# A change to a kernel

A Trainium2 kernel in raw Bass. Each change is traced through the code before it is run; then its result is given, and at the end why.

## The inputs

From the reference program:

~~~python
D_MODEL = 1024
BATCH = 1
SEQ = 1024
DEPTH = 1
DEC_BATCH = 8
DEC_SEQ = 16
PAST_LEN = 256
CHUNK = 64
N_MEM = 256
D_MIX = D_MODEL
D_RWKV = D_MIX // 2
RWKV_HEAD = 64
RWKV_HEADS = D_RWKV // RWKV_HEAD
W_LORA = 64
A_LORA = 64
G_LORA = 128
C_RWKV = 3 * D_RWKV + W_LORA + A_LORA + G_LORA
D_DIFF = D_MIX - D_RWKV
DIFF_HEADS = 4
DIFF_V = D_DIFF // DIFF_HEADS
DIFF_QK = DIFF_V // 2
C_DIFF_QK = DIFF_HEADS * 2 * DIFF_QK
C_DIFF = 2 * C_DIFF_QK + D_DIFF
C_IN = C_RWKV + C_DIFF
MEM_HEADS = 4
MEM_HEAD = D_MODEL // MEM_HEADS
N_GROUPS = 4
EXPERTS_PER_GROUP = 8
N_EXPERTS = N_GROUPS * EXPERTS_PER_GROUP
TOP_K = 2
D_EXPERT = D_MODEL // 2
MOE_BLOCK = 128
Q_BLOCK = 128
DEEPNORM_ALPHA = (2.0 * DEPTH) ** 0.25
DEEPNORM_BETA = (8.0 * DEPTH) ** -0.25
LN_EPS = 1e-5
RMS_EPS = 1e-5
RWKV_GN_EPS = 64e-5
NEG_INF = -1e30
kernel_name = 'hybrid_rwkv7_diffattn_hmoe_stream'
~~~

The reference program's inputs, by name, type and shape:

~~~text
x_prompt: float32 [1, 1024, 1024]
x_sample: float32 [8, 16, 1024]
mem_prompt: float32 [1, 256, 1024]
cache_diff_k: float32 [1, 8, 4, 256, 128]
cache_diff_v: float32 [1, 8, 4, 256, 128]
cache_mem_k: float32 [1, 8, 256, 1024]
cache_mem_v: float32 [1, 8, 256, 1024]
state_rwkv: float32 [1, 8, 8, 64, 64]
state_shift: float32 [1, 8, 1, 1792]
w_in: float32 [1, 1024, 3328]
rwkv_mu: float32 [1, 1792]
rwkv_w0: float32 [1, 512]
rwkv_w2: float32 [1, 64, 512]
rwkv_a0: float32 [1, 512]
rwkv_a2: float32 [1, 64, 512]
rwkv_g2: float32 [1, 128, 512]
rwkv_k_k: float32 [1, 512]
rwkv_k_a: float32 [1, 512]
rwkv_r_k: float32 [1, 8, 64]
rwkv_ln_w: float32 [1, 512]
rwkv_ln_b: float32 [1, 512]
diff_lq1: float32 [1, 64]
diff_lk1: float32 [1, 64]
diff_lq2: float32 [1, 64]
diff_lk2: float32 [1, 64]
diff_subln: float32 [1, 128]
w_out: float32 [1, 1024, 1024]
ln1_g: float32 [1, 1024]
ln1_b: float32 [1, 1024]
mem_wq: float32 [1, 1024, 1024]
mem_wk: float32 [1, 1024, 1024]
mem_wv: float32 [1, 1024, 1024]
mem_wo: float32 [1, 1024, 1024]
ln2_g: float32 [1, 1024]
ln2_b: float32 [1, 1024]
moe_w_group: float32 [1, 1024, 4]
moe_b_group: float32 [1, 4]
moe_w_expert: float32 [1, 1024, 32]
moe_b_expert: float32 [1, 32]
moe_w1: float32 [1, 32, 1024, 512]
moe_w3: float32 [1, 32, 1024, 512]
moe_w2: float32 [1, 32, 512, 1024]
ln3_g: float32 [1, 1024]
ln3_b: float32 [1, 1024]
~~~

## The kernel

This version passes the check below. Parts that the changes do not touch are left out, as marked.

~~~python
from contextlib import ExitStack
import concourse.bass as bass
from concourse import mybir
F32 = mybir.dt.float32
I32 = mybir.dt.int32
U32 = mybir.dt.uint32
ALU = mybir.AluOpType
ACT = mybir.ActivationFunctionType
AX = mybir.AxisListType
ds = bass.ds
P = 128
D = 1024
KT = D // P
SEQ = 1024
PT = SEQ // P
DB, DS = 8, 16
T = SEQ + DB * DS
NT = T // P
# ... lines 19 to 25 left out
N_MEM = 256
NEG = -1e30
LAM_INIT = 0.2
ALPHA = 2.0 ** 0.25
LN_EPS = 1e-5
HALF = 512
def attention_heads(nc, xT, mixT, ident, io):
    c = ExitStack()
    with c:
        def sb(name, shape, dt=F32):
            return c.enter_context(nc.sbuf_tensor(name, shape, dt))
        sems = []
        def sem(name):
            sems.append(c.enter_context(nc.semaphore(name)))
            return sems[-1]
        wh = sb("w_head", [P, KT, 3, P])
        qT = sb("qT", [P, T + DS])
# ... lines 43 to 47 left out
        S = sb("scores", [P, 2, 2, SEQ])
        at = sb("attn", [P, 2, SEQ])
# ... lines 50 to 81 left out
        def _(sp):
# ... lines 83 to 86 left out
            with sp.Fori(0, HEADS) as h:
                sp.wait_ge(proj_done, 1 + h)
                for n in range(3):
                    sp.dma_start(wh[:, :, n, :], io["w_in_diff"][:, :, n, ds(h * P, P)]).then_inc(w_in_, 16)
# ... lines 91 to 98 left out
                sp.dma_start(io["out_diff_k_prompt"][ds(h, 1), :, :].rearrange("o (t p) d -> p (o t) d", p=P),
                             ktok[:, 0:PT, :]).then_inc(kv_out, 16)
                sp.dma_start(io["out_diff_v_prompt"][ds(h, 1), :, :].rearrange("o (t p) d -> p (o t) d", p=P),
                             v[:, 0:PT, :]).then_inc(kv_out, 16)
                sp.dma_start(io["out_diff_k_sample"][ds(h, 1), :, :].rearrange("o p d -> p (o d)"),
                             ktok[:, PT, :]).then_inc(kv_out, 16)
                sp.dma_start(io["out_diff_v_sample"][ds(h, 1), :, :].rearrange("o p d -> p (o d)"),
                             v[:, PT, :]).then_inc(kv_out, 16)
# ... lines 107 to 158 left out
                def link(ins):
                    at_link[0] += 1
                    ins.then_inc(dvec, 1)
                    dve.wait_ge(dvec, CHAIN * h + SETUP + at_link[0])
# ... lines 163 to 204 left out
        def _(act):
# ... lines 206 to 208 left out
            with act.Fori(0, HEADS) as h:
# ... lines 210 to 216 left out
                for n in range(3):
                    nc.scalar.copy(qT[:, CH * n:CH * n + CH], bank()[:, 0:CH]).then_inc(pj_evac, 1)
# ... lines 219 to 248 left out
                dst = mixT[:, ds(4 + h, 1), SEQ:T].rearrange("p o (b i) -> p (o b) i", i=DS)
                nc.scalar.activation(dst, src, ACT.Copy, scale=sub[:, 0:1]).then_inc(pj_evac, 1)
# ... lines 251 to 345 left out
XW = 1 + SEQ + DB * (DS + 1)
TW = DB * (DS + 1)
DECAY = 0.6065306597126334
def rwkv_projection(nc, xT, pool_dmas, pa_d, io):
    with ExitStack() as c:
        def sb(name, shape, dt=F32):
            return c.enter_context(nc.sbuf_tensor(name, shape, dt))
        sems = []
        def sem(name):
            sems.append(c.enter_context(nc.semaphore(name)))
            return sems[-1]
# ... lines 357 to 380 left out
        def _(pool):
            nc.gpsimd.memset(row[:, :, 0:1], 0.0).then_inc(zero, 1)
            pool.dma_start(shift[:], io["shiftT"]).then_inc(s_in, 16)
            with pool.Fori(0, NB // 2) as i:
                for b in range(2):
                    pool.wait_ge(full, 1 + 6 * i)
                    pool.dma_start(w[:, b, :, :].rearrange("p k (o n) -> p k o n", o=1),
                                 io["w_in_rwkv"][:, :, ds(2 * i + b, 1), :]).then_inc(w_got[b], 16)
        @block.scalar
        def _(act):
            act.nop().then_inc(row_ready, 1)
            act.wait_ge(s_in, 16)
            with act.Fori(0, NB // 2) as i:
                for b in range(2):
                    act.wait_ge(row_out, 16 + 32 * i)
                    for q, (c0, n) in enumerate(GROUPS):
# ... lines 397 to 399 left out
                        else:
                            dst = row[:, b, 1 + SEQ:XW].rearrange("p (b i) -> p b i", i=DS + 1)
                            src = ps[:, 3 * b + q, 0:n].rearrange("p (b i) -> p b i", i=DS)
                            nc.scalar.copy(dst[:, :, 1:DS + 1], src).then_inc(copied, 1)
# ... lines 404 to 422 left out
def rwkv(nc, mixT, ident, pa_d, io):
    with ExitStack() as c:
        def sb(name, shape, dt=F32):
            return c.enter_context(nc.sbuf_tensor(name, shape, dt))
        sems = []
        def sem(name):
            sems.append(c.enter_context(nc.semaphore(name)))
            return sems[-1]
# ... lines 431 to 494 left out
        o_mm, o_copied = of_group("o_ready"), of_group("o_copied")
# ... lines 496 to 509 left out
        def first(t):
            return isinstance(t, int) and t == 0
# ... lines 512 to 515 left out
        def each_tile(eng, front, solve, tail):
            front(0, 0, 0)
            solve(0, 0, 0)
            with eng.Fori(0, (PT - 2) // 2) as i:
                solve(2 * i + 1, 1, 0)
                solve(2 * i + 2, 0, 0)
            solve(PT - 1, 1, 0)
            solve(PT, 0, 1)
            tail(PT, 0)
        @block.sync
        def _(sp):
# ... lines 527 to 535 left out
            with sp.Fori(0, PT) as t:
                sp.wait_ge(x_used, 1 + t)
                sp.dma_start(x[:, :, 0:P + 1], pa_d[:, :, ds(P * t, P + 1)]).then_inc(x_got, 16)
            sp.wait_ge(x_used, 1 + PT)
            sp.dma_start(x[:, :, :], pa_d[:, :, 1 + SEQ:XW]).then_inc(x_got, 16)
            for g in range(2):
                sp.wait_ge(st_new[g], 2 * PT)
            sp.dma_start(io["out_state_prompt"], St[:, 0, :, :]).then_inc(st_out, 16)
            for g in range(2):
                sp.wait_ge(st_new[g], 2 * PT + 2)
# ... lines 546 to 605 left out
        FCH, VCH, TCH = 21, 2, 11
        @block.vector
        def _(dve):
            def chain(signal, before):
                at = [0]
                def link(ins):
                    at[0] += 1
                    ins.then_inc(signal, 1)
                    dve.wait_ge(signal, before + at[0])
# ... lines 615 to 786 left out
            def front(t, u, sample):
                shift(t, sample)
                lora_sums(t)
                channel_values(t, u, sample)
# ... lines 791 to 797 left out
        def _(act):
# ... lines 799 to 820 left out
            def output(t):
                act.wait_ge(o_tr, t + 1)
                nc.scalar.copy(mixT[:, 0:4, ds(P * t, P)], g4(ps[:, 3, :])).then_inc(o_mix, 1)
# ... lines 824 to 832 left out
            def solve(t, u, sample):
# ... lines 834 to 858 left out
                if sample:
                    for g in range(2):
                        act.wait_ge(o_mm[g], t + 1)
# ... lines 862 to 865 left out
                else:
                    for g in range(2):
                        act.wait_ge(o_mm[g], t + 1)
# ... lines 869 to 871 left out
            def front(t, u, sample):
                lora_inputs(t, u)
                rates(t)
                norm_roots(t)
                token_values(t, u)
# ... lines 877 to 880 left out
            each_tile(act, front, solve, tail)
        @block.tensor
        def _(pe):
            def lora(t, u):
                pe.wait_ge(lora_in, t + 1)
                if not isinstance(t, int) or t > 1:
# ... lines 887 to 897 left out
            def turns(t, u):
                pe.wait_ge(ch_ready, t + 1)
                for n in range(4):
                    if n >= 2:
                        pe.wait_ge(tr_copied, 4 * t + n - 1)
                    for q in range(4):
                        src = (beta[:, u, q, :], kap[:, u, q, :], kr[:, u, q, 0, :], sh[:, 8 + q, :])[n]
                        mm = nc.tensor.transpose(ps[:, (7, 3)[n % 2], P * q:P * q + P], src, ident[:])
# ... lines 906 to 911 left out
            def turn_output(t):
                pe.wait_ge(o_fin, t + 1)
                for q in range(4):
                    mm = nc.tensor.transpose(ps[:, 3, P * q:P * q + P],
                                             o[:, 2 * q:2 * q + 2, :].rearrange("p h k -> p (h k)"), ident[:])
# ... lines 917 to 935 left out
            def solve(t, u, sample):
                pe.wait_ge(tr_copied, 4 * t + 4)
                for g in range(2):
                    if not first(t):
# ... lines 940 to 947 left out
                for g in range(2):
                    pe.wait_ge(x0[g], t + 1)
                    for h in range(4):
                        mm = nc.tensor.transpose(ps[:, 4 * g + 1, P * h:P * h + P], XT[:, g, h, :], ident[:])
                    mm.then_inc(x_mm[g], 1)
                level(t, 1, sample)
                if not first(t):
                    bonus_and_gate(t - 1, 1 - u)
                level(t, 2, sample)
                if not first(t):
# ... lines 958 to 999 left out
                if not sample:
# ... lines 1001 to 1008 left out
                    for g in range(2):
# ... lines 1010 to 1022 left out
                        mm.then_inc(o_mm[g], 1)
# ... lines 1024 to 1029 left out
                else:
                    for q in range(4):
# ... lines 1032 to 1034 left out
                        for hf in range(2):
# ... lines 1036 to 1044 left out
                            if h == 3:
                                mm.then_inc(o_mm[g], 1)
# ... lines 1047 to 1059 left out
                        pe.wait_ge(st_new[g], 2 * PT + q % 2 + 1)
            def front(t, u, sample):
                lora(t, u)
                norms(t)
                turns(t, u)
# ... lines 1065 to 1072 left out
            each_tile(pe, front, solve, tail)
    return sems
FFN = 512
EXPERTS = 32
# ... lines 1077 to 1081 left out
LOGITS = GROUPS4 + EXPERTS
MH = 4
MSCALE = 1.0 / 16.0
def mix_and_norm(nc, mixT, h1_d, io):
    with ExitStack() as c:
        def sb(name, shape, dt=F32):
            return c.enter_context(nc.sbuf_tensor(name, shape, dt))
        def sem(name):
            return c.enter_context(nc.semaphore(name))
        w = sb("w_out", [P, KT, D])
        g, b = sb("ln1_g", [P, D]), sb("ln1_b", [P, D])
        ms = sb("mix_tile", [P, 3, KT, P])
        x = sb("x_tile", [P, 3, D])
        r = sb("residual", [P, 3, D])
        st = sb("ln_stats", [P, 3, 16])
        bn = sb("bn_stats", [P, 2, 6])
        ps = c.enter_context(nc.psum_tensor("ps_mix", [P, 3, D], F32))
# ... lines 1099 to 1107 left out
        def _(sp):
# ... lines 1109 to 1111 left out
            sp.dma_start(g[:], io["ln1_g"].broadcast_to([P, D])).then_inc(cin, 16)
            sp.dma_start(b[:], io["ln1_b"].broadcast_to([P, D])).then_inc(cin, 16)
            with sp.Fori(0, 3) as i:
                for u in range(3):
                    sp.wait_ge(normed, 1 + 3 * i)
                    sp.dma_start(x[:, u, :], io["x"][ds(3 * P * i + P * u, P), :]).then_inc(x_got[u], 16)
                for u in range(3):
                    sp.wait_ge(h_ready, 3 * i + u + 1)
                    sp.dma_start(h1_d[ds(3 * P * i + P * u, P), :], r[:, u, :]).then_inc(stored[u], 16)
# ... lines 1121 to 1123 left out
        def _(pool):
            pool.wait_ge(cin, 32)
            with pool.Fori(0, 3) as i:
                for u in range(3):
                    pool.wait_ge(mm_done, 1 + 3 * i)
                    nc.gpsimd.tensor_copy(ms[:, u, :, :], mixT[:, :, ds(3 * P * i + P * u, P)]).then_inc(staged, 1)
# ... lines 1130 to 1135 left out
        def _(pe):
            pe.nop().then_inc(mm_done, 1)
            pe.wait_ge(w_got, 16)
            with pe.Fori(0, 3) as i:
                for u in range(3):
                    pe.wait_ge(staged, 3 * i + u + 1)
                    pe.wait_ge(normed, 1 + 3 * i)
                    for n in range(2):
                        for k in range(KT):
                            mm = nc.tensor.matmul(ps[:, u, HALF * n:HALF * n + HALF], ms[:, u, k, :],
                                                  w[:, k, HALF * n:HALF * n + HALF], start=k == 0, stop=k == KT - 1)
                    mm.then_inc(mm_done, 1)
        @block.scalar
        def _(act):
            with act.Fori(0, 3) as i:
# ... lines 1151 to 1154 left out
        def _(dve):
            dve.nop().then_inc(normed, 1)
            with dve.Fori(0, 3) as i:
                at = [0]
                def link(ins):
                    at[0] += 1
                    ins.then_inc(ch, 1)
                    dve.wait_ge(ch, 15 * i + at[0])
                for u in range(3):
                    dve.wait_ge(x_got[u], 16 * i + 16)
                    dve.wait_ge(mm_done, 1 + 3 * i + u + 1)
                    dve.wait_ge(stored[u], 16 * i + 16)
                    link(nc.vector.scalar_tensor_tensor(r[:, u, :], x[:, u, :], ALPHA, ps[:, u, :], ALU.mult, ALU.add))
                    for n in range(2):
                        ins = nc.vector.bn_stats(bn[:, n, :], r[:, u, HALF * n:HALF * n + HALF])
                    link(ins)
                    dve.nop().then_inc(aggr_begun, 1)
                    link(nc.vector.bn_aggr(st[:, u, 0:2], bn[:].rearrange("p n s -> p (n s)")))
                    link(nc.vector.tensor_scalar(st[:, u, 2:3], st[:, u, 1:2], LN_EPS, None, ALU.add))
                    dve.nop().then_inc(var, 1)
                    dve.wait_ge(root, 3 * i + u + 1)
                    link(nc.vector.reciprocal(st[:, u, 4:5], st[:, u, 3:4]))
                    nc.vector.tensor_scalar(r[:, u, :], r[:, u, :], st[:, u, 0:1], st[:, u, 4:5], ALU.subtract,
                                            ALU.mult).then_inc(normed, 1)
def memory_and_router(nc, ident, L, h1_d, h2_d, io):
    with ExitStack() as c:
        def sb(name, shape, dt=F32):
# ... lines 1182 to 1200 stand in the diff
        pT = c.enter_context(nc.psum_tensor("pT", [P, D], F32))
        pM = c.enter_context(nc.psum_tensor("pM", [P, D], F32))
        pS = c.enter_context(nc.psum_tensor("pS", [P, 2 * D], F32))
        kv_done, kv_copied, kv_out = sem("mem_product"), sem("mem_copied"), sem("mem_stored")
        kv_in, w_in_ = sem("mem_weights_in"), sem("attention_weights_in")
        with nc.Block() as block:
            @block.sync
            def _(sp):
                for k in range(4):
                    sp.dma_start(S[:, 512 * k:512 * k + 512].rearrange("p (a t) -> p a t", a=2),
                                 io["memT"][:, 2 * k:2 * k + 2, :]).then_inc(kv_in, 16)
                sp.dma_start(wq[:], io["mem_wk"]).then_inc(kv_in, 16)
                sp.dma_start(wo[:], io["mem_wv"]).then_inc(kv_in, 16)
                sp.dma_start(g[:], io["ln2_g"].broadcast_to([P, D])).then_inc(w_in_, 16)
                sp.dma_start(b[:], io["ln2_b"].broadcast_to([P, D])).then_inc(w_in_, 16)
                sp.dma_start(wr[:, :, 0:GROUPS4], io["w_group"]).then_inc(w_in_, 16)
                sp.dma_start(wr[:, :, GROUPS4:LOGITS], io["w_expert"]).then_inc(w_in_, 16)
                sp.wait_ge(kv_copied, 4)
                sp.dma_start(io["out_mem_k"], cv[:, 0, :, :]).then_inc(kv_out, 16)
# ... lines 1220 to 1222 left out
                sp.dma_start(wq[:], io["mem_wq"]).then_inc(w_in_, 16)
# ... lines 1224 to 1227 left out
            def _(pe):
                pe.wait_ge(kv_in, 96)
                mT = S[:].rearrange("p (k t) -> p k t", k=KT)
                for n in range(8):
                    wgt, m, h = (wq, wo)[n // 4], n // 2 % 2, n % 2
                    if n >= 2:
                        pe.wait_ge(kv_copied, n - 1)
                    for k in range(KT):
                        mm = nc.tensor.matmul(pM[:, HALF * (n % 2):HALF * (n % 2) + HALF], mT[:, k, P * m:P * m + P],
                                              wgt[:, k, HALF * h:HALF * h + HALF], start=k == 0, stop=k == KT - 1)
                    mm.then_inc(kv_done, 1)
                pe.wait_ge(kv_copied, 4)
                for n in range(4):
                    for j in range(4):
                        kt, m = (4 * n + j) // 2, j % 2
                        mm = nc.tensor.transpose(pS[:, HALF * n + P * j:HALF * n + P * j + P],
                                                 cv[:, 0, m, P * kt:P * kt + P], ident[:])
                    mm.then_inc(kv_done, 1)
            @block.scalar
            def _(act):
                for n in range(8):
                    m, h = n // 2 % 2, n % 2
                    act.wait_ge(kv_done, n + 1)
                    dst = (cv[:, 0, m, HALF * h:HALF * h + HALF], mv[:, m, HALF * h:HALF * h + HALF])[n // 4]
                    nc.scalar.copy(dst, pM[:, HALF * (n % 2):HALF * (n % 2) + HALF]).then_inc(kv_copied, 1)
                for n in range(4):
                    act.wait_ge(kv_done, 9 + n)
# ... lines 1255 to 1301 stand in the diff
                pool.wait_ge(normed, t + 1)
                nc.gpsimd.tensor_tensor(r[:], r[:], g[:], ALU.mult).then_inc(scaled, 1)
                pool.wait_ge(scaled, t + 1)
# ... lines 1305 to 1369 stand in the diff
                pe.wait_ge(o_c, t + 1)
                for n in range(2):
                    for k in range(KT):
# ... lines 1373 to 1390 stand in the diff
                for n in range(2):
# ... lines 1392 to 1429 stand in the diff
                link(nc.vector.tensor_reduce(st[:, 0, 0:parts], pS[:, 0:w].rearrange("p (h m) -> p h m", m=N_MEM),
                                             AX.X, ALU.max))
                link(nc.vector.tensor_scalar(st[:, 1, 0:parts], st[:, 0, 0:parts], -MSCALE, None, ALU.mult))
                dve.nop().then_inc(s_max, 1)
                dve.wait_ge(s_exp, t + 1)
                link(nc.vector.reciprocal(st[:, 0, 0:parts], st[:, 2, 0:parts]))
                for h in range(parts):
# ... lines 1437 to 1447 stand in the diff
                dve.nop().then_inc(aggr_begun, 1)
                link(nc.vector.bn_aggr(st[:, 3, 0:2], bn[:].rearrange("p n s -> p (n s)")))
                link(nc.vector.tensor_scalar(st[:, 3, 2:3], st[:, 3, 1:2], LN_EPS, None, ALU.add))
                dve.nop().then_inc(var, 1)
                dve.wait_ge(root, t + 1)
# ... lines 1453 to 1467 stand in the diff
            return c.enter_context(nc.sbuf_tensor(name, shape, dt))
        def sem(name):
            return c.enter_context(nc.semaphore(name))
        bias = sb("router_bias", [P, LOGITS])
        gl, eg = sb("group_logits", [P, NT, 4]), sb("group_hot", [P, NT, 4])
        gt, io4 = sb("group_tmp", [P, NT, 4]), sb("iota_4", [P, 4])
        el, tmp, pos = sb("expert_logits", [P, NT, EXPERTS]), sb("expert_tmp", [P, NT, EXPERTS]), sb(
            "positions", [P, NT, EXPERTS])
        oh = sb("expert_hot", [P, 2, NT, EXPERTS])
        both = sb("both_hot", [P, NT, EXPERTS])
        io32, ioi = sb("iota_32", [P, EXPERTS]), sb("iota_int", [P, MAX_BLOCKS + 2], I32)
        s = sb("route_scalars", [P, 10, NT])
        m2 = sb("slots_float", [P, 2, NT])
        upper, ones = sb("strict_upper", [P, P]), sb("all_ones", [P, P])
        cnt, cnti = sb("expert_counts", [P, 6, EXPERTS]), sb("expert_counts_int", [P, EXPERTS], I32)
        cmp_ = sb("block_compare", [P, MAX_BLOCKS + 2, EXPERTS])
        iob, be = sb("iota_blocks", [P, MAX_BLOCKS + 2]), sb("block_expert_float", [P, MAX_BLOCKS + 2])
        tok = sb("token_numbers", [P, NT], I32)
        pair = sb("slot_values", [P, 2, NT, 3], I32)
# ... lines 1487 to 1496 left out
        def _(sp):
            sp.dma_start(bias[:, 0:4], io["b_group"].broadcast_to([P, 4])).then_inc(b_in, 16)
            sp.dma_start(bias[:, 4:LOGITS], io["b_expert"].broadcast_to([P, EXPERTS])).then_inc(b_in, 16)
# ... lines 1500 to 1503 left out
        def _(pool):
            nc.gpsimd.iota(ioi[:], pattern=[[1, W]], base=0, channel_multiplier=0).then_inc(io_done, 1)
            nc.gpsimd.iota(tok[:], pattern=[[P, NT]], base=0, channel_multiplier=1).then_inc(io_done, 1)
# ... lines 1507 to 1516 left out
            for t in range(NT):
# ... lines 1518 to 1521 left out
            pool.wait_ge(scat, 16 * 2 * NT)
        @block.tensor
        def _(pe):
# ... lines 1525 to 1527 left out
            nc.tensor.matmul(pr[:, 0:NT * EXPERTS], upper[:], flat, start=True, stop=True)
            nc.tensor.matmul(pc[:, 0:NT * EXPERTS], ones[:], flat, start=True, stop=True).then_inc(ranks, 1)
# ... lines 1530 to 1535 left out
        def _(dve):
            n = [0]
            def link(ins):
                n[0] += 1
                ins.then_inc(ch, 1)
                dve.wait_ge(ch, n[0])
            V = nc.vector
            def across(vec, k):
                return vec.rearrange("p (t o) -> p t o", o=1).broadcast_to([P, NT, k])
            def over(row, k):
                return row.rearrange("p (o k) -> p o k", o=1).broadcast_to([P, NT, k])
# ... lines 1547 to 1558 left out
            link(V.tensor_tensor(gl[:], L[:, :, 0:4], over(bias[:, 0:4], 4), ALU.add))
            link(V.tensor_tensor(el[:], L[:, :, 4:LOGITS], over(bias[:, 4:LOGITS], EXPERTS), ALU.add))
            first_of_max(gl[:], eg[:], gt[:], io4[:], 4, s[:, 0, :], s[:, 1, :])
            link(V.tensor_tensor(gt[:], gl[:], across(s[:, 0, :], 4), ALU.subtract))
            hot8 = eg[:].rearrange("p t (g o) -> p (t g) o", o=1).broadcast_to([P, NT * 4, PER_GROUP])
# ... lines 1564 to 1582 left out
            link(V.tensor_copy(pos[:].rearrange("p t e -> p (t e)"), pr[:, 0:NT * EXPERTS]))
            link(V.tensor_copy(cnt[:, 0, :], pc[:, 0:EXPERTS]))
            for t in range(1, NT):
# ... lines 1586 to 1614 left out
def experts(nc, ident, rt, pool_dmas, h2_d, y_d, io):
    with ExitStack() as c:
        def sb(name, shape, dt=F32):
            return c.enter_context(nc.sbuf_tensor(name, shape, dt))
        def sem(name):
            return c.enter_context(nc.semaphore(name))
        w1, w3, w2 = sb("w1", [P, 2, KT, FFN]), sb("w3", [P, 2, KT, FFN]), sb("w2", [P, 2, FFN // P, D])
        tk, gt = sb("slots_to_gather", [P, 2, 3], I32), sb("slots_to_scatter", [P, 2, 3], I32)
        xg = sb("gathered", [P, 2, D])
        xT = sb("gathered_T", [P, 2, KT, P])
        sg, hb, hT = sb("sigmoid", [P, 2, FFN]), sb("hidden", [P, 2, FFN]), sb("hidden_T", [P, 2, FFN // P, P])
        y = sb("expert_out", [P, 2, D])
        pT = c.enter_context(nc.psum_tensor("pT2", [P, 2, HALF], F32))
# ... lines 1628 to 1635 left out
        turned, xT_c, h_mm, sig, hid, h_turned, hT_c, y_mm, y_c, ch = (sem(n) for n in (
# ... lines 1637 to 1640 left out
        def passes(eng):
            return eng.value_load(rt["pairs"][0:1, 0:1], min_val=1, max_val=(MAX_BLOCKS + 1) // 2)
        @block.sync
        def _(sp):
            with sp.Fori(0, passes(sp)) as i:
                for u in range(2):
                    e = sp.value_load(rt["block_expert"][0:1, ds(2 * i + u, 1)], min_val=0, max_val=EXPERTS - 1)
                    sp.wait_ge(h_mm, 2 * i + u + 1)
                    sp.dma_start(w1[:, u, :, :].rearrange("p k (o n) -> p o k n", o=1),
                                 io["moe_w1"][:, ds(e, 1), :, :]).then_inc(w13_in[u], 16)
                    sp.dma_start(w3[:, u, :, :].rearrange("p k (o n) -> p o k n", o=1),
                                 io["moe_w3"][:, ds(e, 1), :, :]).then_inc(w13_in[u], 16)
                    sp.wait_ge(y_mm, 2 * i + u + 1)
                    sp.dma_start(w2[:, u, :, :].rearrange("p k (o n) -> p o k n", o=1),
                                 io["moe_w2"][:, ds(e, 1), :, :]).then_inc(w2_in[u], 16)
                for u in range(2):
                    sp.wait_ge(y_free, 1 + 2 * i)
                    sp.dma_start(gt[:, u, :], io["slots"][ds(2 * P * i + P * u, P), :]).then_inc(gt_in[u], 16)
        @block.gpsimd
        def _(pool):
            def gather(i, u):
                pool.dma_start(tk[:, u, :], io["slots"][ds(2 * P * i + P * u, P), :]).then_inc(tk_in[u], 16)
                pool.wait_ge(tk_in[u], 16 * i + 16)
                pool.nop().then_inc(gather_begun, 1)
                nc.gpsimd.indirect_dma_start(
                    out=xg[:, u, :], out_offset=None, in_=h2_d,
# ... lines 1667 to 1671 left out
            with pool.Fori(0, n) as i:
# ... lines 1673 to 1689 left out
        def _(pe):
# ... lines 1691 to 1693 left out
            with pe.Fori(0, passes(pe)) as i:
                def hidden(u):
                    pe.wait_ge(xg_in[u], 16 * i + 16)
                    for z in range(2):
                        pe.wait_ge(xT_c, 1 + 4 * i + 2 * u + z)
                        for k in range(4):
                            c0 = P * (4 * z + k)
                            mm = nc.tensor.transpose(pT[:, 0, P * k:P * k + P], xg[:, u, c0:c0 + P], ident[:])
# ... lines 1702 to 1705 left out
                    for z, w in enumerate((w1, w3)):
                        for k in range(KT):
                            mm = nc.tensor.matmul(pH[:, u, z, :], xT[:, u, k, :], w[:, u, k, :], start=k == 0,
                                                  stop=k == KT - 1)
                    mm.then_inc(h_mm, 1)
                def output(u):
                    pe.wait_ge(hid, 1 + 2 * i + u + 1)
                    pe.wait_ge(hT_c, 1 + 2 * i + u)
                    for k in range(4):
                        mm = nc.tensor.transpose(pT[:, 1, P * k:P * k + P], hb[:, u, P * k:P * k + P], ident[:])
                    mm.then_inc(h_turned, 1)
                    pe.wait_ge(hT_c, 1 + 2 * i + u + 1)
                    pe.wait_ge(w2_in[u], 16 * i + 16)
                    pe.wait_ge(y_c, 1 + 2 * i + u)
                    for z in range(2):
                        for k in range(4):
                            mm = nc.tensor.matmul(pY[:, z, :], hT[:, u, k, :], w2[:, u, k, HALF * z:HALF * z + HALF],
# ... lines 1723 to 1729 left out
        def _(act):
            for s in (xT_c, hT_c):
                act.nop().then_inc(s, 1)
            with act.Fori(0, passes(act)) as i:
                def rows(u):
                    for z in range(2):
                        act.wait_ge(turned, 1 + 4 * i + 2 * u + z + 1)
                        nc.scalar.copy(xT[:, u, 4 * z:4 * z + 4, :].rearrange("p k t -> p (k t)"),
                                       pT[:, 0, :]).then_inc(xT_c, 1)
# ... lines 1739 to 1745 left out
                for u in range(2):
                    act.wait_ge(h_turned, 2 * i + u + 1)
                    nc.scalar.copy(hT[:, u, :, :].rearrange("p k t -> p (k t)"), pT[:, 1, :]).then_inc(hT_c, 1)
        @block.vector
        def _(dve):
            for s in (hid, y_c):
                dve.nop().then_inc(s, 1)
            with dve.Fori(0, passes(dve)) as i:
# ... lines 1754 to 1764 left out
def combine(nc, h2_d, y_d, io):
    with ExitStack() as c:
        def sb(name, shape, dt=F32):
            return c.enter_context(nc.sbuf_tensor(name, shape, dt))
        def sem(name):
            return c.enter_context(nc.semaphore(name))
        g, b = sb("ln3_g", [P, D]), sb("ln3_b", [P, D])
        h, r = sb("h2_rows", [P, 3, D]), sb("out_rows", [P, 3, D])
        ya = sb("expert_rows", [P, 3, 2, D])
        st, bn = sb("ln3_stats", [P, 3, 16]), sb("bn_stats3", [P, 2, 6])
        cin = sem("ln3_in")
        h_in = [sem(f"h2_in_{u}") for u in range(3)]
# ... lines 1777 to 1783 left out
        def _(sp):
            for u in range(3):
                sp.nop().then_inc(stored[u], 16)
            sp.dma_start(g[:], io["ln3_g"].broadcast_to([P, D])).then_inc(cin, 16)
            sp.dma_start(b[:], io["ln3_b"].broadcast_to([P, D])).then_inc(cin, 16)
            with sp.Fori(0, 3) as i:
                for u in range(3):
                    sp.wait_ge(normed, 1 + 3 * i)
                    sp.dma_start(h[:, u, :], h2_d[ds(3 * P * i + P * u, P), :]).then_inc(h_in[u], 16)
                    sp.dma_start(ya[:, u, :, :], y_d[ds(6 * P * i + 2 * P * u, 2 * P), :].rearrange(
                        "(p z) n -> p z n", z=2)).then_inc(y_in[u], 16)
                for u in range(3):
                    sp.wait_ge(ready, 3 * i + u + 1)
                    sp.dma_start(io["out_y"][ds(3 * P * i + P * u, P), :], r[:, u, :]).then_inc(stored[u], 16)
# ... lines 1798 to 1800 left out
        def _(act):
            with act.Fori(0, 3) as i:
# ... lines 1803 to 1806 left out
        def _(dve):
            dve.nop().then_inc(normed, 1)
            dve.wait_ge(cin, 32)
            with dve.Fori(0, 3) as i:
                at = [0]
                def link(ins):
                    at[0] += 1
                    ins.then_inc(ch, 1)
                    dve.wait_ge(ch, 24 * i + at[0])
                for u in range(3):
                    dve.wait_ge(h_in[u], 16 * i + 16)
# ... lines 1818 to 1836 left out
def setup(nc, xT, ident, io):
    with nc.semaphore("x_in") as x_in, nc.semaphore("zeroed") as zeroed, nc.semaphore("ident_made") as made:
        sems = [x_in, zeroed, made]
        with nc.Block() as block:
# ... lines 1841 to 1845 left out
            def _(pool):
                nc.gpsimd.memset(ident[:], 0.0).then_inc(zeroed, 1)
# ... lines 1848 to 1858 left out
def program(nc, io):
    with ExitStack() as c:
        ident = c.enter_context(nc.sbuf_tensor("ident", [P, P], F32))
        L = c.enter_context(nc.sbuf_tensor("router_logits", [P, NT, LOGITS], F32))
        rt = {
            "slot": c.enter_context(nc.sbuf_tensor("choice_slots", [P, 2, NT], I32)),
            "block_expert": c.enter_context(nc.sbuf_tensor("block_expert", [P, MAX_BLOCKS + 2], I32)),
            "pairs": c.enter_context(nc.sbuf_tensor("block_pairs", [P, 1], I32)),
# ... lines 1867 to 1870 left out
        with nc.sbuf_tensor("mixT", [P, KT, T], F32) as mixT:
            with nc.sbuf_tensor("xT", [P, KT, T], F32) as xT:
                sems = setup(nc, xT, ident, io)
                sems += attention_heads(nc, xT, mixT, ident, io)
                sems += rwkv_projection(nc, xT, pool_dmas, io["pa"], io)
            sems += rwkv(nc, mixT, ident, io["pa"], io)
# ... lines 1877 to 1882 left out
def kernel(**inputs):
# ... lines 1884 to 1888 left out
    arrays, io = {}, {}
# ... lines 1890 to 1892 left out
        io[name] = nc.dram_tensor("in_" + name, array.shape, mybir.dt.from_np(array.dtype), kind="ExternalInput").ap()
        return io[name]
    def take(name, shape):
        io[name] = nc.dram_tensor(name, shape, F32, kind="ExternalOutput").ap()
# ... lines 1897 to 1921 left out
        io[n] = rows(give(n, a[n][0]))
# ... lines 1923 to 1934 left out
    io["h1"] = nc.dram_tensor("h1_rows", (T, D), F32, kind="Internal").ap()
# ... lines 1936 to 1942 left out
        io[n] = io[n + "_rows"].rearrange("(m p) n -> p m n", p=P)
# ... lines 1944 to 1952 left out
    sample = lambda o: o.reshape(HEADS, DB, DS, P).transpose(1, 0, 2, 3)[None]
# ... lines 1954 to 1959 left out
~~~

## The check

Each version is built for the chip and then run in the instruction-level simulator with its race detector on. The run must end, and the outputs must be finite and agree with the reference within bounds. A version can fail by a data race, a semaphore race, a deadlock, NaN or inf, wrong values, a read of memory that it has not written, or a refusal by the build. The simulator fills memory that was never written with NaN and refuses most reads of bytes that still belong to an earlier tile.

## Change 1, to the kernel above

~~~diff
--- before.py
+++ after.py
@@ -1182,19 +1182,19 @@
             return c.enter_context(nc.sbuf_tensor(name, shape, dt))
         def sem(name):
             return c.enter_context(nc.semaphore(name))
+        BUFS = 4
         wq, wo = sb("mem_wq", [P, KT, D]), sb("mem_wo", [P, KT, D])
         mkT, mv = sb("mem_kT", [P, KT, N_MEM]), sb("mem_v", [P, 2, D])
         g, b = sb("ln2_g", [P, D]), sb("ln2_b", [P, D])
         wr = sb("w_router", [P, KT, LOGITS])
-        h1 = sb("h1", [P, D])
-        hT = sb("h_T", [P, KT, P])
-        q = sb("mem_q", [P, D])
+        h1 = sb("h1", [P, 2, D])
+        hT, rT = sb("h1_T", [P, KT, P]), sb("h2_T", [P, KT, P])
         qT = sb("mem_qT", [P, KT, P + DS])
         S = sb("mem_probs", [P, 2 * D])
         PT_ = sb("mem_probs_T", [P, 16, P])
         oT = sb("mem_oT", [P, KT, P])
         r = sb("h2", [P, D])
-        ck, cv = sb("cache_mem_kT", [P, 2, KT, N_MEM]), sb("cache_mem_v", [P, 2, 2, D])
+        ck, cv = sb("cache_mem_kT", [P, BUFS, KT, N_MEM]), sb("cache_mem_v", [P, BUFS, 2, D])
         st = sb("mem_stats", [P, 4, 8])
         bn = sb("bn_stats2", [P, 2, 6])
         zero = sb("zero_row", [1, D])
@@ -1255,47 +1255,61 @@
                     nc.scalar.copy(mkT[:, 2 * n:2 * n + 2, :].rearrange("p k t -> p (k t)"),
                                    pS[:, HALF * n:HALF * n + HALF]).then_inc(kv_copied, 1)
                 act.wait_ge(kv_copied, 12)
-        h_in, h_turned, hT_c = sem("h1_in"), sem("h_turned"), sem("h_T_copied")
-        q_mm, q_c, q_turned, qT_c = sem("q_product"), sem("q_copied"), sem("q_turned"), sem("qT_copied")
+        h_in = [sem("h1_in_even"), sem("h1_in_odd")]
+        h_turned, hT_c, r_turned, rT_c = sem("h1_turned"), sem("h1_T_copied"), sem("h2_turned"), sem("h2_T_copied")
+        q_mm, qT_c, h1_used = sem("q_product"), sem("qT_copied"), sem("h1_used")
         s_mm, s_max, s_exp, s_norm = sem("mem_scores"), sem("mem_max"), sem("mem_exp"), sem("mem_normed")
         p_turned, p_c, o_mm, o_c = sem("probs_turned"), sem("probs_T_copied"), sem("mem_o"), sem("mem_o_copied")
         y_mm, ch, var, root, h_out = sem("wo_product"), sem("dve_chain4"), sem("ln2_var"), sem("ln2_sqrt"), sem("h2_out")
         r_ready, lg_mm, lg_c, pad = sem("h2_ready"), sem("logits_ready"), sem("logits_copied"), sem("pads_zero")
         scaled, normed = sem("ln2_scaled"), sem("ln2_normed")
         aggr_begun = sem("ln2_aggregation_begun")
-        k_in = [sem("cache_k_in_0"), sem("cache_k_in_1")]
-        v_in = [sem("cache_v_in_0"), sem("cache_v_in_1")]
+        k_in = [sem(f"cache_k_in_{n}") for n in range(BUFS)]
+        v_in = [sem(f"cache_v_in_{n}") for n in range(BUFS)]
         block = c.enter_context(nc.Block())
-        VCH = 11
+        VCH = 8
+        def first(t):
+            return isinstance(t, int) and t == 0
+        def each_tile(eng, front, attend, router):
+            front(0, 0)
+            attend(0, 0, 0)
+            with eng.Fori(0, (PT - 2) // 2) as i:
+                attend(2 * i + 1, 1, 0)
+                attend(2 * i + 2, 0, 0)
+            attend(PT - 1, 1, 0)
+            attend(PT, 0, 1)
+            router(PT)
         @block.sync
         def _(sp):
-            sp.nop().then_inc(h_out, 16)
-            for n in range(2):
+            def load(t, u):
+                sp.dma_start(h1[:, u, :], h1_d[ds(P * t, P), :]).then_inc(h_in[u], 16)
+            def store(t):
+                sp.wait_ge(r_ready, t + 1)
+                sp.dma_start(h2_d[ds(P * t, P), :], r[:]).then_inc(h_out, 16)
+            def attend(t, u, sample):
+                if not first(t) and not sample:
+                    sp.wait_ge(h1_used, t)
+                    load(t + 1, 1 - u)
+                if not first(t):
+                    store(t - 1)
+                if sample:
+                    for s in range(BUFS, DB):
+                        sp.wait_ge(s_mm, PT + s - BUFS + 1)
+                        sp.dma_start(ck[:, s % BUFS, :, :], io["cache_mem_kT"][s]).then_inc(k_in[s % BUFS], 16)
+                    for s in range(BUFS, DB):
+                        sp.wait_ge(o_mm, PT + s - BUFS + 1)
+                        sp.dma_start(cv[:, s % BUFS, :, :], io["cache_mem_v"][s]).then_inc(v_in[s % BUFS], 16)
+            load(0, 0)
+            load(1, 1)
+            for n in range(BUFS):
                 sp.dma_start(ck[:, n, :, :], io["cache_mem_kT"][n]).then_inc(k_in[n], 16)
                 sp.dma_start(cv[:, n, :, :], io["cache_mem_v"][n]).then_inc(v_in[n], 16)
-            def load(t):
-                sp.wait_ge(r_ready, 1 + t)
-                sp.dma_start(h1[:], h1_d[ds(P * t, P), :]).then_inc(h_in, 16)
-            def store(t):
-                sp.wait_ge(r_ready, 1 + t + 1)
-                sp.dma_start(h2_d[ds(P * t, P), :], r[:]).then_inc(h_out, 16)
-            with sp.Fori(0, PT) as t:
-                load(t)
-                store(t)
-            load(PT)
-            for s in range(2, DB):
-                sp.wait_ge(s_mm, PT + s - 1)
-                sp.dma_start(ck[:, s % 2, :, :], io["cache_mem_kT"][s]).then_inc(k_in[s % 2], 16)
-            for s in range(2, DB):
-                sp.wait_ge(o_mm, PT + s - 1)
-                sp.dma_start(cv[:, s % 2, :, :], io["cache_mem_v"][s]).then_inc(v_in[s % 2], 16)
-            store(PT)
+            each_tile(sp, lambda t, u: None, attend, store)
             sp.wait_ge(pad, 2)
             sp.dma_start(h2_d[T:T + 1, :], zero[:]).then_inc(h_out, 16)
-            sp.wait_ge(h_out, 16 * (NT + 2))
+            sp.wait_ge(h_out, 16 * (NT + 1))
         @block.gpsimd
         def _(pool):
-            pool.nop().then_inc(r_ready, 1)
             nc.gpsimd.memset(qT[:, :, P:P + DS], 0.0).then_inc(pad, 1)
             nc.gpsimd.memset(zero[:], 0.0).then_inc(pad, 1)
             with pool.Fori(0, NT) as t:
@@ -1305,65 +1319,90 @@
                 nc.gpsimd.tensor_tensor(r[:], r[:], b[:], ALU.add).then_inc(r_ready, 1)
         @block.tensor
         def _(pe):
-            def tile(t, sample):
-                pe.wait_ge(h_in, 16 * t + 16)
+            def turn_h1(t, u):
+                pe.wait_ge(h_in[u], 8 * (t - u) + 16)
+                if not first(t):
+                    if not isinstance(t, int) or t > 1:
+                        pe.wait_ge(p_c, t - 1)
                 for k in range(KT):
-                    mm = nc.tensor.transpose(pT[:, P * k:P * k + P], h1[:, P * k:P * k + P], ident[:])
+                    mm = nc.tensor.transpose(pT[:, P * k:P * k + P], h1[:, u, P * k:P * k + P], ident[:])
                 mm.then_inc(h_turned, 1)
-                pe.wait_ge(hT_c, 2 * t + 1)
-                for n in range(2):
+            def queries(t):
+                pe.wait_ge(hT_c, t + 1)
+                if not isinstance(t, int) or t > 1:
+                    pe.wait_ge(lg_c, 1 + t - 2)
+                for cb in range(KT):
                     for k in range(KT):
-                        mm = nc.tensor.matmul(pM[:, HALF * n:HALF * n + HALF], hT[:, k, :],
-                                              wq[:, k, HALF * n:HALF * n + HALF], start=k == 0, stop=k == KT - 1)
+                        mm = nc.tensor.matmul(pS[:, D + P * cb:D + P * cb + P], wq[:, k, P * cb:P * cb + P],
+                                              hT[:, k, :], start=k == 0, stop=k == KT - 1)
                 mm.then_inc(q_mm, 1)
-                pe.wait_ge(q_c, t + 1)
+            def turn_h2(t):
+                pe.wait_ge(r_ready, t + 1)
                 for k in range(KT):
-                    mm = nc.tensor.transpose(pT[:, P * k:P * k + P], q[:, P * k:P * k + P], ident[:])
-                mm.then_inc(q_turned, 1)
+                    mm = nc.tensor.transpose(pM[:, P * k:P * k + P], r[:, P * k:P * k + P], ident[:])
+                mm.then_inc(r_turned, 1)
+            def logits(t):
+                pe.wait_ge(rT_c, t + 1)
+                for k in range(KT):
+                    mm = nc.tensor.matmul(pS[:, D:D + LOGITS], rT[:, k, :], wr[:, k, :], start=k == 0,
+                                          stop=k == KT - 1)
+                mm.then_inc(lg_mm, 1)
+            def front(t, u):
+                turn_h1(t, u)
+                queries(t)
+            def attend(t, u, sample):
                 pe.wait_ge(qT_c, t + 1)
+                if not first(t):
+                    pe.wait_ge(h1_used, t)
                 if not sample:
                     for h in range(MH):
                         for k in range(2):
                             mm = nc.tensor.matmul(pS[:, N_MEM * h:N_MEM * h + N_MEM], qT[:, 2 * h + k, 0:P],
                                                   mkT[:, 2 * h + k, :], start=k == 0, stop=k == 1)
                     mm.then_inc(s_mm, 1)
-                    pe.wait_ge(s_norm, t + 1)
-                    for n in range(2):
-                        for j in range(4):
-                            mm = nc.tensor.transpose(pT[:, HALF * n + P * j:HALF * n + P * j + P],
-                                                     S[:, HALF * n + P * j:HALF * n + P * j + P], ident[:])
+                    turn_h1(t + 1, 1 - u)
+                    queries(t + 1)
+                else:
+                    pe.wait_ge(pad, 1)
+                    pe.wait_ge(lg_c, 1 + t - 1)
+                    for s in range(DB):
+                        pe.wait_ge(k_in[s % BUFS], 16 * (s // BUFS) + 16)
+                        for h in range(MH):
+                            for k in range(2):
+                                mm = nc.tensor.matmul(pS[32 * h:32 * h + 32, N_MEM * s:N_MEM * s + N_MEM],
+                                                      qT[:, 2 * h + k, DS * s:DS * s + 32],
+                                                      ck[:, s % BUFS, 2 * h + k, :], start=k == 0, stop=k == 1)
+                        mm.then_inc(s_mm, 1)
+                if not first(t):
+                    turn_h2(t - 1)
+                pe.wait_ge(s_norm, t + 1)
+                if not sample:
+                    pe.wait_ge(hT_c, t + 2)
+                for n in range(2 if sample else 1):
+                    if n:
+                        pe.wait_ge(p_c, t + 1)
+                    for j in range(8):
+                        mm = nc.tensor.transpose(pT[:, P * j:P * j + P], S[:, P * (8 * n + j):P * (8 * n + j) + P],
+                                                 ident[:])
                     mm.then_inc(p_turned, 1)
-                    pe.wait_ge(p_c, t + 1)
+                if not first(t):
+                    if not sample:
+                        pe.wait_ge(qT_c, t + 2)
+                    logits(t - 1)
+                pe.wait_ge(p_c, t + 2 if sample else t + 1)
+                if not sample:
                     for cb in range(KT):
                         for k in range(2):
                             mm = nc.tensor.matmul(pM[:, P * cb:P * cb + P], mv[:, k, P * cb:P * cb + P],
                                                   PT_[:, 2 * (cb // 2) + k, :], start=k == 0, stop=k == 1)
                     mm.then_inc(o_mm, 1)
                 else:
-                    pe.wait_ge(pad, 1)
                     for s in range(DB):
-                        pe.wait_ge(k_in[s % 2], 16 * (s // 2) + 16)
-                        for h in range(MH):
-                            for k in range(2):
-                                mm = nc.tensor.matmul(pS[32 * h:32 * h + 32, N_MEM * s:N_MEM * s + N_MEM],
-                                                      qT[:, 2 * h + k, DS * s:DS * s + 32],
-                                                      ck[:, s % 2, 2 * h + k, :], start=k == 0, stop=k == 1)
-                        mm.then_inc(s_mm, 1)
-                    pe.wait_ge(s_norm, t + 1)
-                    for n in range(2):
-                        if n:
-                            pe.wait_ge(p_c, t + 1)
-                        for j in range(8):
-                            mm = nc.tensor.transpose(pT[:, P * j:P * j + P],
-                                                     S[:, P * (8 * n + j):P * (8 * n + j) + P], ident[:])
-                        mm.then_inc(p_turned, 1)
-                    pe.wait_ge(p_c, t + 2)
-                    for s in range(DB):
-                        pe.wait_ge(v_in[s % 2], 16 * (s // 2) + 16)
+                        pe.wait_ge(v_in[s % BUFS], 16 * (s // BUFS) + 16)
                         for cb in range(KT):
                             for k in range(2):
                                 mm = nc.tensor.matmul(pM[:, P * cb + DS * s:P * cb + DS * s + DS],
-                                                      cv[:, s % 2, k, P * cb:P * cb + P],
+                                                      cv[:, s % BUFS, k, P * cb:P * cb + P],
                                                       PT_[:, 2 * s + k, 32 * (cb // 2):32 * (cb // 2) + DS],
                                                       start=k == 0, stop=k == 1)
                         mm.then_inc(o_mm, 1)
@@ -1373,18 +1412,11 @@
                         mm = nc.tensor.matmul(pS[:, HALF * n:HALF * n + HALF], oT[:, k, :],
                                               wo[:, k, HALF * n:HALF * n + HALF], start=k == 0, stop=k == KT - 1)
                 mm.then_inc(y_mm, 1)
-                pe.wait_ge(r_ready, 1 + t + 1)
-                for k in range(KT):
-                    mm = nc.tensor.transpose(pT[:, P * k:P * k + P], r[:, P * k:P * k + P], ident[:])
-                mm.then_inc(h_turned, 1)
-                pe.wait_ge(hT_c, 2 * t + 2)
-                for k in range(KT):
-                    mm = nc.tensor.matmul(pM[:, 0:LOGITS], hT[:, k, :], wr[:, k, :], start=k == 0, stop=k == KT - 1)
-                mm.then_inc(lg_mm, 1)
-                pe.wait_ge(lg_c, t + 1)
-            with pe.Fori(0, PT) as t:
-                tile(t, 0)
-            tile(PT, 1)
+            def router(t):
+                turn_h2(t)
+                pe.wait_ge(lg_c, 1 + t)
+                logits(t)
+            each_tile(pe, front, attend, router)
         @block.scalar
         def _(act):
             def copy_T(dst, src):
@@ -1392,38 +1424,49 @@
                     ins = nc.scalar.copy(dst[:, 4 * n:4 * n + 4, 0:P],
                                          src[:, HALF * n:HALF * n + HALF].rearrange("p (k t) -> p k t", k=4))
                 return ins
-            def tile(t, sample):
-                act.wait_ge(h_turned, 2 * t + 1)
+            def turned_h1(t):
+                act.wait_ge(h_turned, t + 1)
                 copy_T(hT, pT).then_inc(hT_c, 1)
-                act.wait_ge(q_turned, t + 1)
-                copy_T(qT, pT).then_inc(qT_c, 1)
+            def queries(t):
+                act.wait_ge(q_mm, t + 1)
+                copy_T(qT, pS[:, D:2 * D]).then_inc(qT_c, 1)
+            def turned_h2(t):
+                act.wait_ge(r_turned, t + 1)
+                copy_T(rT, pM).then_inc(rT_c, 1)
+            def front(t, u):
+                turned_h1(t)
+                queries(t)
+            def attend(t, u, sample):
+                parts = DB if sample else MH
                 act.wait_ge(s_max, t + 1)
-                parts = DB if sample else MH
                 for h in range(parts):
                     ins = nc.scalar.activation(S[:, N_MEM * h:N_MEM * h + N_MEM], pS[:, N_MEM * h:N_MEM * h + N_MEM],
                                                ACT.Exp, bias=st[:, 1, h:h + 1], scale=MSCALE,
                                                accum_out=st[:, 2, h:h + 1])
                 ins.then_inc(s_exp, 1)
+                if not sample:
+                    turned_h1(t + 1)
+                    queries(t + 1)
+                if not first(t):
+                    turned_h2(t - 1)
                 for n in range(2 if sample else 1):
                     act.wait_ge(p_turned, t + n + 1)
                     copy_T(PT_[:, 8 * n:8 * n + 8, :], pT).then_inc(p_c, 1)
                 act.wait_ge(var, t + 1)
                 nc.scalar.activation(st[:, 3, 3:4], st[:, 3, 2:3], ACT.Sqrt).then_inc(root, 1)
-                act.wait_ge(h_turned, 2 * t + 2)
-                copy_T(hT, pT).then_inc(hT_c, 1)
-            with act.Fori(0, PT) as t:
-                tile(t, 0)
-            tile(PT, 1)
+            each_tile(act, front, attend, turned_h2)
         @block.vector
         def _(dve):
-            def tile(t, sample):
+            def router(t):
+                dve.wait_ge(lg_mm, t + 1)
+                dst = L[:, ds(t, 1), :].rearrange("p o e -> p (o e)")
+                nc.vector.tensor_copy(dst, pS[:, D:D + LOGITS]).then_inc(lg_c, 1)
+            def attend(t, u, sample):
                 at = [0]
                 def link(ins):
                     at[0] += 1
                     ins.then_inc(ch, 1)
                     dve.wait_ge(ch, VCH * t + at[0])
-                dve.wait_ge(q_mm, t + 1)
-                nc.vector.tensor_copy(q[:], pM[:]).then_inc(q_c, 1)
                 parts = DB if sample else MH
                 w = N_MEM * parts
                 dve.wait_ge(s_mm, t + parts if sample else t + 1)
@@ -1437,11 +1480,15 @@
                     ins = nc.vector.tensor_scalar(S[:, N_MEM * h:N_MEM * h + N_MEM], S[:, N_MEM * h:N_MEM * h + N_MEM],
                                                   st[:, 0, h:h + 1], None, ALU.mult)
                 ins.then_inc(s_norm, 1)
+                if not first(t):
+                    router(t - 1)
                 dve.wait_ge(o_mm, t + DB if sample else t + 1)
                 nc.vector.tensor_copy(oT[:].rearrange("p k t -> p (k t)"), pM[:]).then_inc(o_c, 1)
                 dve.wait_ge(y_mm, t + 1)
-                dve.wait_ge(h_out, 16 * t + 16)
-                link(nc.vector.scalar_tensor_tensor(r[:], h1[:], ALPHA, pS[:, 0:D], ALU.mult, ALU.add))
+                if not first(t):
+                    dve.wait_ge(h_out, 16 * t)
+                link(nc.vector.scalar_tensor_tensor(r[:], h1[:, u, :], ALPHA, pS[:, 0:D], ALU.mult, ALU.add))
+                dve.nop().then_inc(h1_used, 1)
                 for n in range(2):
                     ins = nc.vector.bn_stats(bn[:, n, :], r[:, HALF * n:HALF * n + HALF])
                 link(ins)
@@ -1453,15 +1500,9 @@
                 link(nc.vector.reciprocal(st[:, 3, 4:5], st[:, 3, 3:4]))
                 nc.vector.tensor_scalar(r[:], r[:], st[:, 3, 0:1], st[:, 3, 4:5], ALU.subtract,
                                         ALU.mult).then_inc(normed, 1)
-                dve.wait_ge(lg_mm, t + 1)
-                while at[0] < VCH - 1:
-                    link(dve.nop())
-                dst = L[:, ds(t, 1), :].rearrange("p o e -> p (o e)") if not sample else L[:, PT, :]
-                link(nc.vector.tensor_copy(dst, pM[:, 0:LOGITS]))
-                dve.nop().then_inc(lg_c, 1)
-            with dve.Fori(0, PT) as t:
-                tile(t, 0)
-            tile(PT, 1)
+                assert at[0] == VCH
+            dve.nop().then_inc(lg_c, 1)
+            each_tile(dve, lambda t, u: None, attend, router)
 def route(nc, L, rt, pool_dmas, io):
     with ExitStack() as c:
         def sb(name, shape, dt=F32):
~~~

### Trace

1. The diff in order.
- Buffers: `h1` gains 2 slots, `rT` is new, `q` goes, and `ck`/`cv` go from 2 to 4 slots.
- Semaphores: `h_in` becomes a pair. `r_turned`, `rT_c` and `h1_used` are new, `q_c`/`q_turned` go, and `k_in`/`v_in` have 4 each. `VCH` goes from 11 to 8, and `each_tile` peels tiles 0, 7 and 8.
- SP: loads run ahead, stores trail by one tile, and the initial nop on `h_out` goes.
- Pool: the initial nop on `r_ready` goes.
- PE: q^T goes straight into `pS[:, D:2D]`, h2 turns into `pM`, logits go into `pS[:, D:D+36]`, and probabilities go into `pT`.
- ACT and DVE: reordered to match, with `lg_c` primed by a nop.

2. Space, in bytes per partition. wq and wo 65536, mkT and mv 16384, g and b 8192, wr 1152, h1 8192, hT and rT 8192, qT 4608, S 8192, PT_ 8192, oT 4096, r 4096, ck and cv 65536, st and bn 176, zero 4096: 206640. Outer printed tensors: ident 512, L 1296, slot 72, the block table (about 50 blocks) about 208, pairs 4. The sum is about 208732. The Trainium skill gives about 208 KiB usable, 212992, so about 4260 remain. Lines 1867 to 1870 and 1877 to 1882 are left out. `memory_and_router` takes no `mixT`, so nothing printed keeps `mixT` alive. PSUM stays at 2+2+4 banks: pT 0-1, pM 2-3, pS 4-7.

3. Does `h_in[u]` count correctly with `8 * (t - u) + 16`? Tiles 0 and 1 wait for 16. Tile 2 in slot 0 waits for 32, tile 3 in slot 1 for 32, and tile 8 in slot 0 for 80, which is five loads (0, 2, 4, 6, 8). `load(t + 1, 1 - u)` follows `sp.wait_ge(h1_used, t)`, so tile t-1 has left that slot. The `h1_used` nop follows a linked add that waits for its own completion, and that add came after `y_mm`, hence after PE's transposes. Two loads of one slot are never in flight together.

4. Query layout: lhsT is `wq[:, k, P*cb...]` and rhs is `hT[:, k, :]`, giving output [feature, token], exactly qT block cb. Each group has k==0 start and finishes before the next, so clearing a bank's bits hurts nothing.

5. Can `queries(T)` overwrite logits that are still unread? It waits for `lg_c >= T-1`. Within `attend(t)`, T=t+1 and the latest logits are t-2. After `router(t-2)` DVE has made lg_c 1+(t-1)=t, equal to T-1. T=2 needs 1, which is the nop. T=8 in `attend(7)` needs 7, so router(5) is done. In the sample tile, `pe.wait_ge(lg_c, 1 + t - 1)` asks 8: router(6). Final `router(8)` asks 9: router(7). In the other direction, logits(t-1) waits for `qT_c >= t+2`, so ACT has left banks 6-7.

6. Sample logits(7) land in bank 6, where sample scores stood. PE has already waited for `s_norm >= 9`, which follows the exponentials over all of pS, and DVE's max precedes those. Banks 4-5: the scores of t wait for `h1_used >= t`, so DVE's read of the previous wo product has completed. The wo product itself follows s_norm. This closes the conflicts on pS.

7. pT: `turn_h1(t+1)` within `attend(t)` follows p_c >= t, both explicitly and from the previous tile. For T=1 the last reader is ACT's hT(0) copy, covered by `hT_c >= 1` in `queries(0)`. Probabilities wait for `hT_c >= t+2`. In the sample tile, n=0 has p_c >= 8 behind it from `attend(7)`, n=1 waits for 9, and the o products wait for 10. `p_turned` rises once per ordinary tile, and ACT asks t+n+1: 9 and 10 at the end.

8. pM: turn_h2(t-1) follows `o_c >= t` of the previous tile. The o product follows `rT_c >= t` inside `logits(t-1)`. The last `turn_h2(8)` follows `o_c >= 9`. All ordered.

9. SBUF reuse. hT(t+1) is written after `h_turned`, which PE raises behind queries(t). The Trainium skill says matmuls complete in program order. qT(t+1) follows q_mm(t+1), issued behind scores(t). rT(t) follows r_turned, behind logits(t-1). PT_ of the next tile follows p_turned, behind the o products. S of the next tile is written after p_turned of this one. oT is overwritten after y_mm. Nothing is left open.

10. `r` and `h_out`: without the nop, stores 0..t-1 give 16t, and DVE waits for 16t before rewriting r. PE's turn_h2(t-1) precedes y_mm(t), which DVE also awaits. The final count is 9 stores plus the zero row, 160 = 16*(NT+1). `r_ready` has lost its nop, and its waits read t+1 in the store and in turn_h2. The zero row is issued after the last DVE wait on h_out, so it cannot fill an earlier count.

11. Does DVE's chain come to 8? reduce 1, scale 2, reciprocal 3, residual 4, bn_stats 5, bn_aggr 6, eps 7, reciprocal 8. The assertion holds, and every tile starts at 8t. `router` adds no link, so its copy does not touch `ch`.

12. Cycle check at a middle tile. PE scores give s_mm, DVE's max gives s_max, and ACT exponentiates, then copies hT(t+1), on which PE queries wait. ACT then copies qT. PE turns h2(t-1) after r_ready t, from work before this tile. DVE normalises without needing PE. PE turns probabilities and needs only rT from ACT for logits; ACT has that step before its p_turned wait, and r_turned precedes p_turned on PE. DVE's router(t-1) then receives lg_mm, followed by o_mm. ACT's var wait needs y_mm, which needs nothing further from ACT. SP's store(t-1) needs only r_ready t. No cycle.

13. Sample caches: s=4 waits for `s_mm >= 9`, the first sample score, and refills slot 0. PE asks k_in[0] >= 32 for s=4. s=7 waits for 12. Values wait for o_mm 9..12 likewise. DVE asks 16 for both s_mm and o_mm. For s=4..7 SP queues all keys before values, and PE needs the keys first. qT columns reach 112+32=144, with padding zeroed behind `pad`.

14. Forecast: no fault in the printed lines. The riskiest access is logits(t-1) sharing bank 6 with the early queries. It is closed by `pe.wait_ge(qT_c, t + 2)` and the lg_c wait in `queries`. The remaining doubt is the narrow SBUF margin with some allocations left out.

Verdict before the run: it passes the check (chance of passing: 88 in 100).

### Result

The version passed the check.

## Why change 1 passed

A near version deadlocked:

~~~text
DeadlockException: Deadlock detected!
simulate(): machine quiescent with 44 timeline(s) still parked — deadlock:
  core 0 I-6047: parked on SemWait { wait: SyncWait { sync_type: semaphore, id: 111, ant_name: Some("ln2_normed"), wait_mode: sem_ge_reg, wait_value: None, wait_reg: Some("Pool_tmp_6044") }, receive_overhead_ns: 35 }
  core 0 I-6294: parked on SemWait { wait: SyncWait { sync_type: semaphore, id: 254, ant_name: Some("logits_copied"), wait_mode: sem_ge_reg, wait_value: None, wait_reg: Some("PE_tmp_6265") }, receive_overhead_ns: 29 }
[cut]
~~~

From that version to this one:

~~~diff
--- before.py
+++ after.py
@@ -1331,5 +1331,5 @@
                 pe.wait_ge(hT_c, t + 1)
                 if not isinstance(t, int) or t > 1:
-                    pe.wait_ge(lg_c, t - 1)
+                    pe.wait_ge(lg_c, 1 + t - 2)
                 for cb in range(KT):
                     for k in range(KT):
@@ -1365,5 +1365,5 @@
                 else:
                     pe.wait_ge(pad, 1)
-                    pe.wait_ge(lg_c, t - 1)
+                    pe.wait_ge(lg_c, 1 + t - 1)
                     for s in range(DB):
                         pe.wait_ge(k_in[s % BUFS], 16 * (s // BUFS) + 16)
@@ -1415,5 +1415,5 @@
             def router(t):
                 turn_h2(t)
-                pe.wait_ge(lg_c, t)
+                pe.wait_ge(lg_c, 1 + t)
                 logits(t)
             each_tile(pe, front, attend, router)
@@ -1502,4 +1502,5 @@
                                         ALU.mult).then_inc(normed, 1)
                 assert at[0] == VCH
+            dve.nop().then_inc(lg_c, 1)
             each_tile(dve, lambda t, u: None, attend, router)
 def route(nc, L, rt, pool_dmas, io):
~~~

The easiest place to break is `queries`, which PE runs one tile ahead. In `attend(t)` the call `queries(t + 1)` comes before `logits(t - 1)`, and both use `pS` from column D. The last logits already issued are those of t-2, so the wait may ask for no more than `router(t-2)`.

With `dve.nop().then_inc(lg_c, 1)`, `lg_c` stands at 1 + (t-1) = t after that router copy. `pe.wait_ge(lg_c, 1 + t - 2)`, called with t+1, asks for t. It can be met, and it still ensures that the older logits have been read.

The near version asked for the same number, since `t - 1` equals `1 + t - 2`, but lacked the nop. In `attend(1)`, `queries(2)` asked for 1, which only `router(0)` gives. That copy needs `logits(0)`, queued on PE behind the same wait. I-6294, parked on "logits_copied" through a PE register, fits this first loop trip. I-6047, Pool on "ln2_normed", is likely downstream: with PE stopped, tile 1 never reaches normalisation.

The rule comes from the code: a wait must not require an increment that depends on later work in the same engine's stream.

The trace in hindsight. Step 5 decided it: "T=2 needs 1, which is the nop" is the point at which the near version stopped, and its values 7, 8 and 9 recount correctly. One clause of step 12 is false: PE does not need "only rT from ACT for logits", since in an ordinary tile it also runs `pe.wait_ge(qT_c, t + 2)` before them, as step 5 says. ACT copies qT before rT, so this closes no cycle. Step 12 traced the cycle without the `lg_c` wait and so relies on step 5 there. Step 2's table of "about 50 blocks" is a guess, because the value of `MAX_BLOCKS` is not printed, and it left the allocations on left-out lines uncounted; the pass settles the doubt over space for the build. The pass also leaves no cycle in the simulated run. It does not settle behaviour on the chip, which was not run.

To carry over. When a change moves one tile's PE work ahead of an earlier tile's logits, list the increments that can already have happened at each moved wait, counting any priming nop, and check that the threshold needs nothing queued later on that engine.
